# A change to a kernel

A Trainium2 kernel in raw Bass. Each change is traced through the code before it is run; then its result is given, and at the end why.

## The inputs

From the reference program:

~~~python
D_MODEL = 1024
BATCH = 1
SEQ = 512
DEPTH = 2
N_EVEN = (DEPTH + 1) // 2
N_ODD = DEPTH // 2
GLA_HEADS = 4
GLA_DK = 64
GLA_DV = 128
GLA_GATE_RANK = 16
GLA_GATE_TAU = 16.0
GLA_CHUNK = 64
DSA_HEADS = 4
DSA_HEAD_DIM = 128
IDX_HEADS = 8
IDX_DIM = 64
DSA_TOPK = 256
POOL_WINDOWS = (2, 4, 8, 16)
POOL_GROUPS = 4
POOL_CH = 128
SB_HEADS = 4
SB_HEAD_DIM = 128
BLOCK_Q = 128
ROPE_THETA = 10000.0
NORM_EPS = 1e-6
D_FF = ((8 * D_MODEL + 3 * 256 - 1) // (3 * 256)) * 256
AB_SPLITS = (GLA_HEADS * GLA_DK, GLA_HEADS * GLA_DK, GLA_HEADS * GLA_DV, GLA_GATE_RANK,
             GLA_HEADS * GLA_DV,
             DSA_HEADS * DSA_HEAD_DIM, DSA_HEADS * DSA_HEAD_DIM, DSA_HEADS * DSA_HEAD_DIM,
             IDX_HEADS * IDX_DIM, IDX_DIM, IDX_HEADS)
AB_IN = sum(AB_SPLITS)
D_MIX_AB = GLA_HEADS * GLA_DV + DSA_HEADS * DSA_HEAD_DIM
CD_SPLITS = (POOL_GROUPS * POOL_CH, SB_HEADS * SB_HEAD_DIM, SB_HEADS * SB_HEAD_DIM,
             SB_HEADS * SB_HEAD_DIM)
def setup_inputs(seed=0):
    out = dict(first_inputs(seed))
    for name, value in second_inputs(seed + 1).items():
        if name != "x":
            out[name + "_2"] = value
    for name, value in third_inputs(seed + 2).items():
        if name != "x":
            out[name + "_3"] = value
    return out
def setup_inputs(seed=0):
    import zlib
    import numpy as np
    out = dict(_drawn_inputs(seed))
    spreads = {}
    factors = {'gla_gate_b': 8.0,
     'dsa_q_norm': 3.217,
     'dsa_k_norm': 3.867,
     'ctx_3': 8.0,
     'c_ctx_3': 8.0,
     'b_mod_3': 8.0,
     'g_pre_mix_3': 7.602,
     'g_post_mix_3': 7.729,
     'g_pre_mlp_3': 7.663,
     'g_post_mlp_3': 8.0,
     'ret_decay_logit_3': 8.0,
     'sgu_w_s_3': 3.231,
     'sgu_b_s_3': 8.0,
     'sgu_norm_3': 8.0,
     'w_branch_a_3': 3.412,
     'w_branch_b_3': 3.709}
    for name, (base, spread) in spreads.items():
        noise = np.random.default_rng([zlib.crc32(name.encode()), seed]).standard_normal(out[name].shape)
        drawn = base * np.exp(spread * noise) if base else spread * noise
        out[name] = __import__('jax').numpy.asarray(drawn.astype(out[name].dtype))
    for name, factor in factors.items():
        out[name] = (out[name] * factor).astype(out[name].dtype)
    return out
~~~

## The kernel

This version passes the check below. Parts that the changes do not touch are left out, as marked.

~~~python
from contextlib import ExitStack, contextmanager
import numpy as np
import concourse.bass as bass
from concourse import mybir
F32 = mybir.dt.float32
F32R = mybir.dt.float32r
I32 = mybir.dt.int32
ALU = mybir.AluOpType
ACT = mybir.ActivationFunctionType
AX = mybir.AxisListType
P = 128
S = 512
D = 1024
KD = D // P
# ... lines 15 to 24 left out
RING = 4
SLOT = 8 * P
ADA_RING = 4
POOL = 58
SPLIT_RING = 2
ACT_ROWS = 8
TRIG = (12, 13, 10, 11)
FIRST_ROWS = (0, 2, 4, 6, 8, 14, 16, 18, 20, 22, 24, 26, 28, 34, 36, 38)
# ... lines 33 to 83 left out
def late_constants():
# ... lines 85 to 89 left out
    cols = np.tile(np.arange(64, dtype=np.float32), S // 64)
    freqs = (np.float32(10000.0) ** (-np.arange(32, dtype=np.float32) / 32)).astype(np.float32)
    ang = np.concatenate([rows[:, None] * freqs, cols[:, None] * freqs], axis=-1).astype(np.float64).T
# ... lines 93 to 105 left out
VECTORS = [
    ("mix_norm", 2 * D), ("ffn_norm", 2 * D), ("ada_b", 2 * 6 * D), ("gla_gate_b", 256), ("gla_out_norm", P),
    ("dsa_q_norm", P), ("dsa_k_norm", P), ("pool_scale", 4 * P), ("sb_q_norm", P), ("sb_k_norm", P),
    ("norm_mix_2", 2 * D), ("norm_ffn_2", 2 * D), ("norm_final_2", D), ("m_conv_w_2", 4 * D), ("m_conv_b_2", D),
    ("m_head_norm_2", D), ("c_b_in_2", 2 * D), ("c_dw_w_2", CONV * D), ("c_dw_b_2", D), ("c_ln_g_2", D),
    ("c_ln_b_2", D), ("c_b_out_2", D), ("f_conv_w_2", 2 * 3 * 2 * FF), ("f_conv_b_2", 2 * 2 * FF),
    ("b_mod_3", 6 * D), ("g_pre_mix_3", D), ("g_post_mix_3", D), ("g_pre_mlp_3", D), ("g_post_mlp_3", D),
# ... lines 113 to 118 left out
STAGES = [
    ("iq", "feat", 4, 8), ("ik", "feat", 1, 8), ("dv", "tok", 4, 8), ("gv", "tok", 4, 8), ("gq", "feat", 2, 8),
# ... lines 121 to 148 left out
def projection_keys():
    keys = []
    for name, kind, tiles, _ in STAGES:
        keys += [(name, t) for t in range(tiles)]
        if name == "ik":
            keys += [("iw", t) for t in range(NB)] + [("glow", 0)]
        if name == "mqk":
# ... lines 156 to 162 stand in the diff
    for t in range(1, 10):
        k += [("stat_d", t - 1)] if t <= 8 else []
        k += [("rot_d", t - 2)] if t >= 2 else []
    k += [("kdt", t) for t in range(2)] + [("att", h) for h in range(4)]
    units = [(b, h) for b in range(NB) for h in range(4)]
# ... lines 168 to 172 left out
    k += [("ss", 1), ("bc", 1), ("ss", 2), ("bc", 2)]
    k += [("stat_s", t) for t in range(8)] + [("z", 0, j) for j in range(NB)]
    for slot in range(SB_SLOTS):
# ... lines 176 to 180 left out
    k += [("ss", 3), ("bc", 3), ("ss", 4), ("bc", 4)]
    k += [("acol", 0)]
    for slot in range(10):
# ... lines 184 to 190 left out
    k += [("ss", 5), ("bc", 5), ("ss", 6), ("bc", 6), ("ssc", 0), *(("dw", t) for t in range(KD)), ("lnm", 0), ("lnv", 0), ("ss", 7), ("bc", 7)]
    k += [("ss", 8), ("ss", 9), ("bc", 9), ("bc", 8)]
# ... lines 193 to 198 left out
    k += [("ssy", 0), ("ss", 10), ("bc", 10), ("ssy", 1)]
# ... lines 200 to 226 left out
class Ring:
    def __init__(self, banks, full, empty, keys):
        self.banks, self.full_sem, self.empty_sem = banks, full, empty
        self.number = {key: n for n, key in enumerate(keys)}
# ... lines 231 to 236 left out
    def filled(self, key):
        return self.full_sem, self.number[key] + 1
    def emptied(self, key):
        n = self.number[key]
        return self.empty_sem[n % RING], n // RING + 1
class Chip:
    def __init__(self, nc, ctx, dram):
        self.dram = dram
        def sb(name, shape, dt=F32):
            return ctx.enter_context(nc.sbuf_tensor(name, shape, dt))
        def sem(name):
            return ctx.enter_context(nc.semaphore(name))
# ... lines 249 to 252 left out
        with ExitStack() as rows:
            self.ada = rows.enter_context(nc.sbuf_tensor("ada_ring", [P, (ADA_RING - 1) * D], F32))
            self.cond = rows.enter_context(nc.sbuf_tensor("cond", [P, 2 * D], F32))
        self.late_r = sb("late_rounded", [P, (ADA_RING + 1) * D], F32R)
        self.sq_const = sb("squares", [P, len(SQUARES) * P])
        self.other = sb("others", [P, sum(v.shape[1] for v in other_constants().values())])
        self.vec = sb("vectors", [P, NV])
# ... lines 260 to 263 left out
        self.mod = sb("mod", [P, 4 * 48])
        self.gain = sb("gain", [P, 9 * 8])
        self.acc = sb("ada_acc", [P, 8])
        self.small = sb("small", [P, 208])
# ... lines 268 to 276 left out
        with ExitStack() as mlstm:
            mlstm.enter_context(nc.sbuf_tensor("below_m_lo", [P, (KD + 36) * S], F32))
# ... lines 279 to 285 left out
        self.sgu_w = self.cond[:, 3 * S:4 * S]
        self.sgu_b = self.cond[:, 2 * S:3 * S]
        banks = [ctx.enter_context(nc.psum_tensor(n, [P, RING, S], F32)) for n in ("proj_banks", "mix_banks")]
        self.proj = Ring(banks[0], sem("proj_full"), [sem(f"proj_empty{i}") for i in range(RING)], projection_keys())
        self.mix = Ring(banks[1], sem("mix_full"), [sem(f"mix_empty{i}") for i in range(RING)], mixing_keys())
        self.landed = [sem(f"w_landed{i}") for i in range(RING)]
        self.first_rows = [sem(f"first_row{i}") for i in range(len(FIRST_ROWS))]
        self.ada_landed = [sem(f"ada_landed{i}") for i in range(ADA_RING)]
# ... lines 294 to 300 stand in the diff
            "p_head", "hm_ready", "hsq_ready", "den_abs", "u_ready", "u_centred", "u_sq", "u_normed", "u_act",
            "x_ready", "r_normed", "ctx_sq", "ctx_scaled", "hc_ready", "final_sq", "final_summed", "final_sum", "vs_var", "vs_std", "vs_ready", "lg_abs", "lg_ready", "table_arg", "table_ready",
            "pr_ready", "sgu_ready", "merged", "relu_ready", "mlp_raw", "mlp_hi", "mlp_mid", "y_sq", "y_summed", "out_ready", "out_stored",
        )}
        self.first_chunk, n = {}, 0
        self.first_split, m = {}, 0
        for s in STAGES:
            self.first_chunk[s[0]] = n
# ... lines 309 to 312 left out
    def T(self, i, n=1):
        return self.pool[:, i * S:(i + n) * S]
    def X(self, k):
        return self.x[:, k * S:(k + 1) * S]
    def H(self, k):
        return self.h[:, k * S:(k + 1) * S]
    def ada_slot(self, row):
        q = row % ADA_RING
        if q < ADA_RING - 1:
            return self.ada[:, q * D:(q + 1) * D]
        return self.cond[:, D:2 * D] if row < 80 else self.T(56, 2)
    def ada_has_landed(self, row):
        return self.ada_landed[row % ADA_RING], 16 * (row // ADA_RING + 1)
    def last_mid(self, n, raw=None, rows=None):
        raw, rows = raw or self.relu_raw, rows or self.ada
# ... lines 328 to 332 left out
    def late_tile(self, i):
        src = self.ada if i < 4 else self.cond
        return src[:, (i % 4) * S:(i % 4 + 1) * S]
# ... lines 336 to 357 left out
    def ctx(self, k):
        return self.ada[:, k * CTX:(k + 1) * CTX]
    def q_scale(self, h):
        return self.small[:, 192 + NB * h:192 + NB * (h + 1)]
    def k_scale(self, h):
        return self.small[:, 176 + NB * h:176 + NB * (h + 1)]
    def ctx_square(self, k):
        return self.cond[:, k * CTX:(k + 1) * CTX]
# ... lines 366 to 369 left out
    def m_limit(self, h):
        return self.cond[:, (h % 2) * S:(h % 2 + 1) * S]
    def m_floor(self, h):
        return self.cond[:, (2 + h % 2) * S:(3 + h % 2) * S]
# ... lines 374 to 390 left out
    def const(self, name):
        at = 0
        for k, v in other_constants().items():
            if k == name:
                return self.other[:, at:at + v.shape[1]]
            at += v.shape[1]
        raise KeyError(name)
    def v(self, name, k=0, n=1):
        return self.vec[:, VCOL[name] + k:VCOL[name] + k + n]
    def m(self, layer, part, k=0, n=1):
        at = 48 * layer + 8 * part + k
        return self.mod[:, at:at + n]
    def g(self, use, k=0, n=1):
        return self.gain[:, 8 * use + k:8 * use + k + n]
    def slot(self, chunk):
        i = chunk % RING
        return self.w[:, i * SLOT:(i + 1) * SLOT]
# ... lines 408 to 415 left out
    def link(self, ins):
        self.done(ins, self.chain)
    def done(self, ins, sem):
        ins.then_inc(sem, 1)
        self.eng.wait_ge(sem, self.next(sem))
# ... lines 421 to 425 left out
MODULATED = {0: (0, 0, 0, 1), 1: (1, 0, 3, 2), 2: (2, 1, 0, 3), 3: (3, 1, 3, 4), 9: (4, 2, 0, 6), 10: (5, 2, 3, 7)}
NORM_OF = {stage: r for r, stage in NORM_AFTER.items()}
PLAIN = {4: ("norm_mix_2", 0), 5: ("norm_ffn_2", 0), 6: ("norm_mix_2", 8), 7: ("norm_ffn_2", 8)}
PLAIN_SPLIT = (4, 5, 7)
SQ0, RSTD = 44, 54
def stat_count(norm):
    return norm if norm < 9 else norm - 1
def h_count(norm, k):
# ... lines 434 to 444 stand in the diff
    for stage in STAGES:
        name, kind, tiles, kt = stage
        first, total = c.first_chunk[name], chunks_of(stage)
        if kt == FT:
            split = c.first_split[name]
            with sp.Fori(0, 2) as i:
                for q in range(12):
                    sp.wait_ge(s["w_split"], i * 12 + (split + q - RING + 1))
                    w = pieces(kt)[q % 3] * P
                    src = d["w_" + name][bass.ds(i * 4 + q // 3, 1)].rearrange("o p f -> p (o f)")[:, (q % 3) * SLOT:(q % 3) * SLOT + w]
                    sp.dma_start(c.slot(first + q)[:, 0:w], src).then_inc(c.landed[(first + q) % RING], 16)
            continue
        looped = kind in ("loop", "branch")
# ... lines 458 to 465 stand in the diff
            use0 = proj.number[(name, 0)]
            with sp.Fori(1, total // RING) as i:
                for q in range(RING):
                    if kind == "branch":
                        if q < 3:
                            sp.wait_ge(s["w_split"], 3 * (i - 1) + (c.first_split[name] + q + 1))
                        else:
                            sp.wait_ge(proj.full_sem, 6 * (i - 1) + (use0 + 6))
                    elif name in SPLIT:
                        sp.wait_ge(s["w_split"], RING * (i - 1) + (c.first_split[name] + q + 1))
                    else:
                        sp.wait_ge(proj.full_sem, use0 + (RING // per) * (i - 1) + q // per + 1)
                    sp.dma_start(c.slot(first + q), d["w_" + name][bass.ds(i * RING + q, 1)].rearrange("o p f -> p (o f)")) \
                        .then_inc(c.landed[(first + q) % RING], 16)
    for k in range(KD):
        sp.wait_ge(s["out_ready"], k + 1)
        sp.dma_start(d["out"][k * P:(k + 1) * P, :], c.X(k)).then_inc(s["out_stored"], 16)
    sp.wait_ge(s["out_stored"], 16 * KD)
def chunk_use(c, chunk):
    name = [s[0] for s in STAGES if c.first_chunk[s[0]] <= chunk][-1]
    if name in SPLIT and (name != "br" or (chunk - c.first_chunk[name]) % 4 < 3):
        n = chunk - c.first_chunk[name]
        return c.sem["w_split"], c.first_split[name] + (n if name != "br" else 3 * (n // 4) + n % 4) + 1
    _, kind, tiles, kt = STAGE[name]
    n = chunk - c.first_chunk[name]
# ... lines 491 to 498 left out
def gpsimd_program(nc, pool, c):
    d, s = c.dram, c.sem
    row = lambda ap: ap.partition_broadcast(P)
    pool.dma_start(c.cond[:, 0:D], row(d["c"])).then_inc(s["c_loaded"], 16)
    for dst, src in (
        (c.T(31).bitcast(I32), row(d["positions"])),
        (c.wsmall[:, :], d["w_small"]), (c.gate_up[:, :], d["gla_gate_up"]), (c.m_bias[:, :], d["m_bias"]),
    ):
        pool.dma_start(dst, src).then_inc(s["setup"], 16)
    def modulation(first, count):
        dram = first + len(FIRST_ROWS)
        for q in range(ADA_RING):
            if first > 0:
                pool.wait_ge(s["ada_used"], first + q - ADA_RING + 1)
            pool.dma_start(c.ada_slot(first + q), d["ada"][dram + q]).then_inc(c.ada_landed[q], 16)
        with pool.Fori(1, count // ADA_RING) as i:
            for q in range(ADA_RING):
# ... lines 516 to 523 stand in the diff
    ):
        pool.dma_start(dst, src).then_inc(s["late"], 16)
    pool.wait_ge(s["gla_ready"], 2)
    modulation(32, 48)
    pool.wait_ge(*c.proj.filled(("up0", 2 * FT - 1)))
    pool.dma_start(c.pool_w, d["pool_w"]).then_inc(s["pool_loaded"], 16)
    pool.wait_ge(s["ada_used"], 80)
    pool.dma_start(c.cond[:, 0:D], row(d["c_3"])).then_inc(s["cond_loaded"], 16)
    pool.dma_start(c.cond[:, D:2 * D], row(d["c_ctx_3"])).then_inc(s["cond_loaded"], 16)
    modulation(80, 48)
    pool.wait_ge(s["m_lo_ready"], KD)
    pool.dma_start(c.ada[:, 0:KD * CTX].rearrange("p (k t) -> p k t", k=KD), d["ctx"].rearrange("(k p) t -> p k t", p=P)).then_inc(s["ctx_loaded"], 16)
    pool.wait_ge(*c.proj.filled(("dn2", 7)))
    for t in range(KD):
        for n, k in enumerate(range(CONV - PE_TAPS[t], CONV)):
# ... lines 539 to 542 left out
    pool.wait_ge(*c.mix.filled(("ss", 9)))
# ... lines 544 to 548 left out
def tensor_program(nc, pe, c):
    s, proj, mix, T, H = c.sem, c.proj, c.mix, c.T, c.H
    mm = nc.tensor.matmul
    def open_bank(ring, key):
        pe.wait_ge(*ring.may_fill(key))
        return ring.bank(key)
    def feature_tile(name, t, rhs, n=S, ready=None):
        bank = open_bank(proj, (name, t))
        per = pieces(STAGE[name][3])
        k = 0
        for q, size in enumerate(per):
            chunk = c.first_chunk[name] + t * len(per) + q
            pe.wait_ge(*c.chunk_landed(chunk))
            for i in range(size):
                if ready is not None:
                    pe.wait_ge(*ready(k))
                last = mm(bank[:, 0:n], c.slot(chunk)[:, i * P:(i + 1) * P], rhs(k), start=k == 0, stop=k == sum(per) - 1)
                k += 1
        last.then_inc(proj.full_sem, 1)
    def first_pair(name, r, lo):
        split0 = c.first_split[name]
        keep_clock(open_bank(proj, (name, 0)))
        for k in range(KD):
            pe.wait_ge(s["h_rounded"], 8 * SPLIT_NORMS.index(r) + k + 1)
            w = slice(k * P, (k + 1) * P)
# ... lines 574 to 579 left out
        for t in range(2):
            for k in range(KD):
                pe.wait_ge(s["h_ready"], h_count(r, k))
                last = mm(proj.bank((name, t)), c.hi(split0 + t)[:, k * P:(k + 1) * P], lo(k), start=False, stop=k == KD - 1)
            last.then_inc(proj.full_sem, 1)
    def pair_step(name, k, hi, lo, first=0):
        split0, w = c.first_split[name], slice(k * P, (k + 1) * P)
        for t in range(2):
            bank = open_bank(proj, (name, t)) if k == first else proj.bank((name, t))
            if k == first:
# ... lines 590 to 594 left out
    def split_loop(name, hi, lo, ready, norm=None, started=False):
# ... lines 596 to 598 left out
        def four_tiles(i, first=0):
            for j in range(first, 4):
# ... lines 601 to 603 left out
                for q, size in enumerate(per):
                    n = j * len(per) + q
                    pe.wait_ge(s["w_split"], i * (4 * len(per)) + (split0 + n + 1))
                    for b in range(size):
                        if j == 0 and ready is not None and ready(k) is not None:
                            pe.wait_ge(*ready(k))
# ... lines 610 to 625 left out
        bank, n = open_bank(proj, (name, t)), c.first_split[name] + t
# ... lines 627 to 650 left out
    def token_tiles(name, part, lhs, toks=4, between=None):
        for q in range(4):
            chunk = c.first_chunk[name] + 4 * part + q
# ... lines 654 to 664 left out
    def sum_squares(key, ready, tile, count, n=S, first=0, end=None):
        bank = open_bank(mix, key) if first == 0 else mix.bank(key)
        for k in range(first, end or count):
            pe.wait_ge(*ready(k))
            last = mm(bank[:, 0:n], c.square("ones"), tile(k), start=k == 0, stop=k == count - 1)
        if end is None:
# ... lines 671 to 677 left out
    def norm(r):
        n = stat_count(r)
        if r > 0:
            keep_clock(open_bank(mix, ("ss", r)))
# ... lines 682 to 690 left out
        if r > 0:
            keep_clock(open_bank(mix, ("bc", r)))
        pe.wait_ge(s["rstd_ready"], r + 1)
        spread_rows(r, 1)
    def row_sums(r, squares, first, last):
        bank = (open_bank(mix, ("ss", r)) if first else mix.bank(("ss", r)))[0:4, 0:P]
        for j in range(NB):
            ins = mm(bank, c.const("pick")[:, 4 * j:4 * j + 4], squares[:, j * P:(j + 1) * P], start=first and j == 0,
# ... lines 699 to 701 left out
    def spread_rows(r, at):
        bank = open_bank(mix, ("bc", r))
        for j in range(NB):
            last = mm(bank[:, j * P:(j + 1) * P], c.const("sel")[0:4, j * P:(j + 1) * P], T(RSTD)[0:4, at * P:(at + 1) * P], start=True, stop=True)
        last.then_inc(mix.full_sem, 1)
    def swap(key, name, src):
        mm(open_bank(mix, key), c.square(name), src, start=True, stop=True).then_inc(mix.full_sem, 1)
    def h_ready(r):
        return lambda k: (s["h_ready"], h_count(r, k))
    def h_tok(k, t):
        return c.h[:, k * S + t * P:k * S + (t + 1) * P]
# ... lines 713 to 724 stand in the diff
                bank = open_bank(proj, ("iw", n))
                for k in range(KD):
                    last = mm(bank[:, 0:8], h_tok(k, n), c.wsmall[:, 32 * k + 16:32 * k + 24], start=k == 0, stop=k == 7)
                last.then_inc(proj.full_sem, 1)
            bank = open_bank(proj, ("glow", 0))
            for k in range(KD):
                last = mm(bank[0:16, :], c.wsmall[:, 32 * k:32 * k + 16], H(k), start=k == 0, stop=k == 7)
            last.then_inc(proj.full_sem, 1)
    def value_half(n):
        q, half = n // 2, n % 2
        chunk = c.first_chunk["dv"] + q
        pe.wait_ge(*c.chunk_landed(chunk))
        for t in range(2 * half, 2 * half + 2):
# ... lines 738 to 742 left out
    pe.wait_ge(s["iq_ready"], 5)
# ... lines 744 to 757 left out
    for name in ("gq", "gk"):
        for t in range(STAGE[name][2]):
            feature_tile(name, t, H)
    def gla_transpose(t):
        if t == 0:
            pe.wait_ge(s["gla_ready"], 2)
        bank = open_bank(mix, ("kdt", t))
# ... lines 765 to 767 left out
    def gla_scores(h):
        bank, r = open_bank(mix, ("att", h)), 64 * (h % 2)
        for n in range(NB):
            w = slice(n * P, (n + 1) * P)
# ... lines 772 to 775 left out
        bank = open_bank(mix, ("kv", t, e))
# ... lines 777 to 782 left out
    def gla_values(h):
# ... lines 784 to 786 left out
        bank = open_bank(mix, ("o", h))
        for n in range(NB):
            w = slice(n * P, (n + 1) * P)
# ... lines 790 to 797 left out
        bank = proj.bank(("gr", t)) if half else open_bank(proj, ("gr", t))
# ... lines 799 to 830 left out
    for t in range(10):
# ... lines 832 to 842 left out
        if 2 <= t <= 5:
            pe.wait_ge(s["head_normed"], t - 1)
# ... lines 845 to 858 left out
    pe.wait_ge(s["head_roped"], 8)
# ... lines 860 to 898 left out
    def stick_scores(h):
        pe.wait_ge(s["head_normed"], 4 + h + 1)
# ... lines 901 to 904 left out
    def stick_sums(h):
        pe.wait_ge(s["sp_ready"], h + 1)
        sp = T(34 + 3 * (h % 2), 3)
# ... lines 908 to 919 left out
        bank = open_bank(mix, ("sb", h))
# ... lines 921 to 930 left out
        if slot in SB_SCORES:
            stick_scores(SB_SCORES[slot])
        if slot in SB_SUMS:
            stick_sums(SB_SUMS[slot])
        if slot in SB_VALUES:
# ... lines 936 to 944 left out
        bank, squares = open_bank(mix, ("stat_s", t - 1)), T(20 + (t - 1) % 2)
# ... lines 946 to 972 left out
        bank = open_bank(proj, key)
# ... lines 974 to 978 left out
    bank = open_bank(mix, ("acol", 0))
    for j in range(NB):
        last = nc.tensor.transpose(bank[:, 4 * j:4 * j + 4], T(29)[0:4, j * P:(j + 1) * P], c.square("ident")[0:4, 0:4])
# ... lines 982 to 1039 left out
        bank = open_bank(mix, ("dw", t - 1))
# ... lines 1041 to 1073 left out
    for t in range(9):
        if t < 8:
            if t == 0:
                pe.wait_ge(s["h_ready"], h_count(9, KD - 1))
# ... lines 1078 to 1082 left out
    pe.wait_ge(s["head_roped"], 16)
# ... lines 1084 to 1118 left out
        bank = open_bank(mix, ("four", t))
# ... lines 1120 to 1124 left out
        bank = open_bank(mix, ("sgu", t))
# ... lines 1126 to 1135 left out
    with pe.Fori(0, 4) as i:
        for j in range(12):
# ... lines 1138 to 1151 left out
            at = (0, 4, 6)[g - 3]
            for k, src in enumerate(srcs):
                last = mm(proj.banks[:, u % RING, :], c.slot(ch)[:, (at + k) * P:(at + k + 1) * P], src,
# ... lines 1155 to 1161 left out
    sum_squares(("ssy", 1), lambda k: (s["y_summed"], KD - 2) if k == 0 else proj.emptied(("dnr", KD - 1)), lambda k: H((4, y_square(KD - 1))[k]), 2)
ATT = (16, 20, 21, 9)
TRI = (0, 512, 896, 1152, 1280)
RP = (24, 25, 26, 53, 54, 55)
MIXED_M = 12
def scalar_program(nc, act, c):
    s, proj, mix, T, H, X = c.sem, c.proj, c.mix, c.T, c.H, c.X
    st = Steps(act, s["act_chain"])
    def f(out, in_, func, **kw):
        return nc.scalar.activation(out, in_, func, **kw)
    def copy_out(ring, key, dst, func=ACT.Copy, rows=P, n=S, **kw):
        act.wait_ge(*ring.filled(key))
        st.last(f(dst, ring.bank(key)[0:rows, 0:n], func, **kw), ring.emptied(key))
    eps = c.const("eps")
    def root(key, dst, count, n=S):
        copy_out(mix, key, dst, ACT.Sqrt, n=n, scale=1.0 / count, bias=eps)
    def round_h(r, k):
        act.wait_ge(s["h_raw"], 8 * PLAIN_SPLIT.index(r) + k + 1)
        st.done(f(c.norm_hi(r, k), H(k), ACT.Copy), s["h_rounded"])
    def round_chunk(name, n):
        split, chunk = c.first_split[name] + n, c.first_chunk[name] + n
# ... lines 1183 to 1189 left out
    def round_ahead(name, i, j):
        split, chunk = c.first_split[name] + j + SPLIT_RING, c.first_chunk[name] + j + SPLIT_RING
        act.wait_ge(c.landed[chunk % RING], i * 16 + 16 * (chunk // RING + 1))
        st_round(f(c.hi(split), c.slot(chunk), ACT.Copy))
    def round_down(layer):
        for n in range(SPLIT_RING, 3 * KD):
# ... lines 1196 to 1202 left out
            if layer == 3 and n >= 3 * KD - KD:
                k = n - 3 * KD + KD
                act.wait_ge(s["ctx_scaled"], k + 1)
                st.done(f(c.ctx(k), c.ctx(k), ACT.Identity, scale=c.g(6, k), bias=c.m(3, 0, k)), s["hc_ready"])
# ... lines 1207 to 1212 left out
            if k == KD - 1:
                prepare(NORM_OF[name])
            square(NORM_OF[name], k)
    def set_table(func):
# ... lines 1217 to 1223 stand in the diff
            act.wait_ge(s["x_ready"], KD + k + 1)
        st.done(f(T(SQ0 + k), X(k), ACT.Square), s["sq_ready"])
        if r == 8:
            st.done(f(H(k), X(k), ACT.Square, scale=c.v("norm_final_2", k)), s["final_sq"])
# ... lines 1228 to 1231 left out
    def norm(r):
# ... lines 1233 to 1235 left out
                    prepare(r)
                square(r, k)
        act.wait_ge(*mix.filled(("ss", r)))
        ins = f(T(RSTD)[0:4, 0:P], mix.bank(("ss", r))[0:4, 0:P], ACT.Sqrt, scale=1.0 / D, bias=eps[0:4, :])
# ... lines 1240 to 1246 stand in the diff
                round_h(r, k)
    def final_norms():
        act.wait_ge(s["final_sum"], 1)
        both = T(RSTD)[0:4, 2 * P:3 * P]
        f(both, both, ACT.Sqrt, scale=1.0 / D, bias=c.const("eps_squared")[0:4, :]).then_inc(s["final_sum"], 1)
        f(T(RSTD)[0:4, 0:P], mix.bank(("ss", 8))[0:4, 0:P], ACT.Sqrt, scale=1.0 / D, bias=eps[0:4, :]).then_inc(mix.emptied(("ss", 8))[0], 1)
        shift_and_round(9)
    def shift_and_round(r):
        use, layer, part, ready = MODULATED[r]
        act.wait_ge(s["mod_ready"], ready)
        for k in range(KD):
            act.wait_ge(s["xn_ready"], 8 * list(MODULATED).index(r) + k + 1)
            if r in SPLIT_NORMS:
                st.done(f(c.norm_hi(r, k), H(k), ACT.Identity, bias=c.m(layer, part, k)), s["h_rounded"])
            else:
                f(H(k), H(k), ACT.Identity, bias=c.m(layer, part, k)).then_inc(s["h_ready"], 1)
    def head_stat(ring, key, raw, sq, scale=1.0):
# ... lines 1264 to 1270 stand in the diff
    act.wait_ge(s["constants"], 16 * 2)
    norm(0)
# ... lines 1273 to 1282 stand in the diff
        copy_out(proj, ("iw", n), c.small[:, 8 + 8 * n:16 + 8 * n], n=8, scale=(8 ** -0.5) * (64 ** -0.5))
    copy_out(proj, ("glow", 0), T(53)[0:16, :], rows=16)
    n = 0
    for b in range(1, NB):
        for h in range(8):
            if n >= 2:
                act.wait_ge(s["idx_used"], n - 1)
            copy_out(mix, ("idx", b, h), T(20 + n % 2)[:, 0:P * (b + 1)], ACT.Relu, n=P * (b + 1))
            n += 1
    for t in range(4):
        copy_out(proj, ("dv", t), T(34 + t))
    for t in range(2):
        act.wait_ge(*mix.filled(("gate", t)))
        f(T(54 + t), mix.bank(("gate", t)), ACT.Identity, bias=c.v("gla_gate_b", t))
        st.last(f(T(56 + t), mix.bank(("gate", t)), ACT.Abs, bias=c.v("gla_gate_b", t)), mix.emptied(("gate", t)))
    st.link(f(T(56, 2), T(56, 2), ACT.Exp, scale=-1.0))
    st.done(f(T(56, 2), T(56, 2), ACT.Ln, bias=c.const("one")), s["gate_ready"])
    for t in range(4):
        copy_out(proj, ("gv", t), T(30 + t))
    for t in range(2):
        copy_out(proj, ("gq", t), T(26 + t), scale=64 ** -0.5)
    for t in range(2):
        copy_out(proj, ("gk", t), T(28 + t))
    for n in range(2, 4):
        trig(n)
    for t in range(2):
        act.wait_ge(s["span_ready"], t + 1)
# ... lines 1310 to 1313 left out
        last = T(56 + t).rearrange("p (n c) -> p n c", c=CHUNK)[:, :, CHUNK - 1:CHUNK]
        st.done(f(c.small[:, 40 + 8 * t:48 + 8 * t].unsqueeze(2), last, ACT.Exp, scale=1 / 16), s["decay_ready"])
    for t in range(9):
        if 2 <= t < 4:
            act.wait_ge(s["head_normed"], t - 1)
# ... lines 1319 to 1326 left out
    for t in range(2):
        copy_out(mix, ("kdt", t), T(14 + t))
# ... lines 1329 to 1331 left out
    def gla_evict(key):
# ... lines 1333 to 1335 left out
        if kind == "stat_o":
            copy_out(mix, ("stat_o", 0), T(52)[:, 0:P], ACT.Sqrt, n=P, scale=1.0 / P, bias=eps)
        if kind == "gr" and key[2] == 1:
            copy_out(proj, ("gr", t), T(22 + t))
    units = [(b, h) for b in range(NB) for h in range(4)]
    for n in range(len(units) + 2):
        if n < 16:
# ... lines 1343 to 1345 left out
            st.done(f(z, z, ACT.Exp, scale=c.q_scale(h)[:, b:b + 1], bias=c.small[:, 56 + n % 2:57 + n % 2],
                      accum_out=c.small[:, 58 + n % 2:59 + n % 2]), s["p_ready"])
# ... lines 1348 to 1386 left out
    for t in range(9):
        if t < 8:
            if 2 <= t < 4:
                act.wait_ge(s["head_normed"], 4 + t - 1)
# ... lines 1391 to 1409 left out
        st.link(f(l, l, ACT.Exp, scale=-1.0))
        st.done(f(l, l, ACT.Ln, bias=c.const("one")), s["z_ready"])
# ... lines 1412 to 1418 left out
    for slot in range(SB_SLOTS):
# ... lines 1420 to 1426 left out
        if slot in SB_SCORES:
            softplus_parts(SB_SCORES[slot])
        if slot in SB_SUMS:
            stick_weights(SB_SUMS[slot])
        if slot in SB_VALUES:
# ... lines 1432 to 1467 left out
    def round_head(h):
        for k in range(2):
            act.wait_ge(s["mixed"], 4 + 2 * h + k + 1)
            f(c.mout_hi(2 * h + k), H(2 * h + k), ACT.Copy).then_inc(s["m_hi"], 1)
    for slot in range(12):
# ... lines 1473 to 1542 left out
    for k in range(KD):
        act.wait_ge(s["u_normed"], k + 1)
        st.done(f(H(k), T(11 + k), ACT.Silu, scale=c.v("c_ln_g_2", k), bias=c.v("c_ln_b_2", k)), s["u_act"])
        f(c.cout_hi(k), H(k), ACT.Copy).then_inc(s["u_hi"], 1)
# ... lines 1547 to 1563 left out
    for t in range(8):
        if t >= 2:
            act.wait_ge(s["head_roped"], 8 + t - 1)
# ... lines 1567 to 1573 left out
        for n, (at, width) in enumerate(TABLES):
# ... lines 1575 to 1607 left out
    def gate_tiles(i, last=False):
# ... lines 1609 to 1624 left out
    gate_tiles(3, last=True)
# ... lines 1626 to 1636 left out
    def relu_tiles(i, last=False):
# ... lines 1638 to 1646 left out
    for k in range(KD):
# ... lines 1648 to 1653 left out
        f(H(y_square(k)), c.late_tile(k), ACT.Square).then_inc(proj.emptied(("dnr", k))[0], 1)
# ... lines 1655 to 1674 left out
TAPS_BEFORE = [sum(PE_TAPS[:t]) for t in range(KD + 1)]
PAD = S + CONV - 1
def diagonal(c, t, n):
    at = (TAPS_BEFORE[t] + n) * P
# ... lines 1679 to 1684 left out
def vector_program(nc, dve, c):
    s, proj, mix, T, H, X, small = c.sem, c.proj, c.mix, c.T, c.H, c.X, c.small
    st = Steps(dve, s["dve_chain"])
    v = nc.vector
    def tt(out, a, b, op):
        return v.tensor_tensor(out, a, b, op)
# ... lines 1691 to 1696 left out
    def ada_row(row, cond, column):
        dve.wait_ge(*c.ada_has_landed(row))
        w = c.ada_slot(row)
        v.tensor_tensor_reduce(w, w, cond, 1.0, 0.0, ALU.mult, ALU.add, column).then_inc(s["ada_used"], 1)
# ... lines 1701 to 1705 left out
    def add_bias(layer, first, n, bias, at):
        cols = c.mod[:, 48 * layer + first:48 * layer + first + n]
        st.link(tt(cols, cols, c.v(bias, at + first, n), ALU.add))
# ... lines 1709 to 1720 left out
    def inverse_root(r):
        dve.wait_ge(*mix.emptied(("ss", r)))
        st.done(v.reciprocal(T(RSTD)[0:4, P:2 * P], T(RSTD)[0:4, 0:P]), s["rstd_ready"])
# ... lines 1724 to 1734 left out
    def scale_tiles(r):
        dve.wait_ge(*mix.filled(("bc", r)))
        rstd = mix.bank(("bc", r))
        for k in range(KD):
            if r in MODULATED:
                st.done(stt(H(k), X(k), c.g(MODULATED[r][0], k), rstd, ALU.mult, ALU.mult), s["xn_ready"])
            else:
                name, at = PLAIN[r]
                ins = stt(H(k), X(k), c.v(name, at + k), rstd, ALU.mult, ALU.mult)
                if r in SPLIT_NORMS:
                    st.done(ins, s["h_raw"])
                else:
                    ins.then_inc(s["h_ready"], 1)
                    dve.wait_ge(s["h_ready"], h_count(r, k))
        dve.sem_inc(*mix_release(mix, ("bc", r)))
        if r in SPLIT_NORMS:
            for k in range(KD):
                dve.wait_ge(s["h_rounded"], 8 * SPLIT_NORMS.index(r) + k + 1)
                hi = c.norm_hi(r, k).bitcast(F32)
                if r in MODULATED:
                    use, layer, part, _ = MODULATED[r]
                    ins = stt(c.norm_lo(r, k), H(k), c.m(layer, part, k), hi, ALU.add, ALU.subtract)
                else:
                    ins = tt(c.norm_lo(r, k), H(k), hi, ALU.subtract)
                ins.then_inc(s["h_ready"], 1)
                dve.wait_ge(s["h_ready"], h_count(r, k))
    def rest_chunk(name, n):
        split, chunk = c.first_split[name] + n, c.first_chunk[name] + n
# ... lines 1763 to 1765 left out
    def rest_ahead(name, i, j):
        split, chunk = c.first_split[name] + j + SPLIT_RING, c.first_chunk[name] + j + SPLIT_RING
# ... lines 1768 to 1775 left out
    def residual(stage, gate=None, bias=None, after=None):
        r = [r for r in NORM_AFTER if NORM_AFTER[r] == stage][0]
        for k in range(KD):
# ... lines 1779 to 1787 left out
            elif bias is not None:
                ins = stt(X(k), proj.bank(key), bias(k), X(k), ALU.add, ALU.add)
# ... lines 1790 to 1796 left out
    def rotation_table(n):
# ... lines 1798 to 1800 left out
        st.link(ts(T(42), T(41), 1 / (2 * np.pi), ALU.mult, phase / (2 * np.pi), ALU.add))
        st.link(ts(T(42), T(42), ROUND, ALU.add, ROUND, ALU.subtract))
        st.link(stt(out, T(42), -TURN[0], T(41), ALU.mult, ALU.add))
        st.link(stt(out, T(42), -TURN[1], out, ALU.mult, ALU.add))
        st.link(stt(out, T(42), -TURN[2], out, ALU.mult, ALU.add))
# ... lines 1806 to 1821 stand in the diff
        rotation_table(n)
    dve.wait_ge(s["trig_ready"], 2)
    st.link(ts(T(13), T(13), c.const("sign_i"), ALU.mult))
    def rotate(key, dst, src, cos, sin, tmp, sem):
        dve.wait_ge(*mix.filled(key))
        st.last(tt(tmp, mix.bank(key), sin, ALU.mult), mix.emptied(key))
        st.link(tt(dst, src, cos, ALU.mult))
        st.done(tt(dst, dst, tmp, ALU.add), sem)
    for t in range(5):
        rotate(("rot_i", t), T(t), T(5 + t), T(12), T(13), T(31), s["iq_ready"])
# ... lines 1832 to 1834 left out
    for b in range(1, NB):
# ... lines 1836 to 1838 left out
        for h in range(8):
            rel, w = T(20 + n % 2), small[:, 8 + 8 * b + h:9 + 8 * b + h]
            dve.wait_ge(*mix.emptied(("idx", b, h)))
            if h == 0:
                st.link(ts(score[:, 0:P * b], rel[:, 0:P * b], w, ALU.mult))
                st.done(stt(score[:, P * b:width], rel[:, P * b:width], w, c.square("causal_neg"), ALU.mult, ALU.add), s["idx_used"])
            else:
                st.done(stt(score[:, 0:width], rel[:, 0:width], w, score[:, 0:width], ALU.mult, ALU.add), s["idx_used"])
            n += 1
    top8 = small[:, 120:128]
# ... lines 1849 to 1858 left out
    dve.wait_ge(s["gate_ready"], 1)
    for t in range(2):
# ... lines 1861 to 1866 left out
        st.done(tt(g.rearrange("p (n c) -> p n c", c=CHUNK), bn[:, :, CHUNK - 1:CHUNK].broadcast_to([P, NCH, CHUNK]),
                   bn, ALU.subtract), s["span_ready"])
# ... lines 1869 to 1871 left out
    for t in range(2):
        dve.wait_ge(s["decay_ready"], t + 1)
# ... lines 1874 to 1877 left out
        st.done(tt(T(26 + t), T(26 + t), e[3], ALU.mult), s["gla_ready"])
# ... lines 1879 to 1972 left out
    def ada_in_loop(i, q, layer, ctx):
# ... lines 1974 to 1981 left out
        v.tensor_tensor_reduce(w, w, c.cond[:, 0:D], 1.0, 0.0, ALU.mult, ALU.add, c.acc[:, q:q + 1]).then_inc(s["ada_used"], 1)
        dve.wait_ge(s["ada_used"], i * 4 + row + 1)
    def ada_columns(i, layer, ctx):
        done = 11 * (layer - 1)
        for n in range(2 if ctx else 1):
            to = 48 * layer if n == 0 else 3 * 48
            v.tensor_copy(c.mod[:, bass.ds(i * 4 + to, 4)], c.acc[:, 4 * n:4 * n + 4]).then_inc(s["ada_copied"], 1)
# ... lines 1989 to 2037 left out
    def pooled(g):
        dve.wait_ge(*proj.emptied(("cu", g)))
        src = T(g)
        for n in range(g + 1):
            sh, dst = 2 ** n, T(4 + n % 2)
            st.link(tt(dst[:, sh:S], src[:, sh:S], src[:, 0:S - sh], ALU.add))
            st.link(v.tensor_copy(dst[:, 0:sh], src[:, 0:sh]))
            src = dst
# ... lines 2046 to 2062 left out
    def softplus(h):
        z, sp = T(28 + 3 * (h % 2), 3)[:, 0:TRI[4]], T(34 + 3 * (h % 2), 3)[:, 0:TRI[4]]
# ... lines 2065 to 2083 left out
    for slot in range(SB_SLOTS):
        if slot < 8:
            rest_s(8 + slot + SPLIT_RING)
        if slot in SB_SUMS:
            stick_left(SB_SUMS[slot])
        if slot in SB_SOFT:
            softplus(SB_SOFT[slot])
        if slot in SB_VALUES:
# ... lines 2092 to 2108 left out
        bank = proj.bank(("mqk", t))
# ... lines 2110 to 2171 left out
    for slot in range(12):
# ... lines 2173 to 2283 left out
    def final_norms():
        both = T(RSTD)[0:4, 2 * P:3 * P]
        dve.wait_ge(*mix.filled(("ss", 9)))
        st.link(ts(both, mix.bank(("ss", 8))[0:4, 0:P], EPS, ALU.mult))
        tt(both, both, mix.bank(("ss", 9))[0:4, 0:P], ALU.add).then_inc(s["final_sum"], 1)
        dve.wait_ge(s["final_sum"], 2)
        dve.sem_inc(*mix_release(mix, ("ss", 9)))
        st.done(v.reciprocal(T(RSTD)[0:4, 3 * P:4 * P], both), s["rstd_ready"])
        dve.wait_ge(*mix.emptied(("ss", 8)))
        st.done(v.reciprocal(T(RSTD)[0:4, P:2 * P], T(RSTD)[0:4, 0:P]), s["rstd_ready"])
        scale_tiles(9)
        dve.wait_ge(*mix.filled(("bc", 8)))
        for k in range(KD):
            st.done(stt(X(k), X(k), c.v("norm_final_2", k), mix.bank(("bc", 8)), ALU.mult, ALU.mult), s["x_ready"])
        dve.sem_inc(*mix_release(mix, ("bc", 8)))
# ... lines 2299 to 2308 left out
    own, before, after = (T(at, 2)[:, 0:width] for at, width in TABLES)
# ... lines 2310 to 2352 left out
    for t in range(2):
        key = ("sgu", t)
        dve.wait_ge(*mix.filled(key))
        for g in range(2):
            r = slice(64 * g, 64 * g + 64)
            bias = c.sgu_b[r, (2 * t + g) * P:(2 * t + g + 1) * P].unsqueeze(1).broadcast_to([64, NB, P])
# ... lines 2359 to 2366 left out
    def branch_tiles(i, last=False):
        for n in range(2):
# ... lines 2369 to 2377 left out
            for g in range(3):
# ... lines 2379 to 2381 left out
                dst = out if g == 0 else T(30)
                tt(dst, proj.banks[:, u % RING, :], T(24 + 3 * n + g), ALU.mult).then_inc(proj.empty_sem[u % RING], 1)
# ... lines 2384 to 2394 left out
    branch_tiles(3, last=True)
    def post_norm(stage, r, y, at, gain, sem):
# ... lines 2397 to 2400 left out
        for k in range(KD):
            st.link(stt(y(at + k), y(at + k), c.g(gain, k), T(RSTD), ALU.mult, ALU.mult))
            st.done(tt(X(k), X(k), y(at + k), ALU.add), sem)
# ... lines 2404 to 2406 left out
    def square_tiles(i, last=False):
        for j in range(4):
# ... lines 2409 to 2416 left out
            at = i * (4 * S)
# ... lines 2418 to 2475 left out
def lay_out(a):
# ... lines 2477 to 2502 left out
    small = np.concatenate([ab[:, 1024:1040], ab[:, 3664:3672], mw[:, 3072:3080]], 1)
# ... lines 2504 to 2531 left out
~~~

## The check

Each version is built for the chip and then run in the instruction-level simulator with its race detector on. The run must end, and the outputs must be finite and agree with the reference within bounds. A version can fail by a data race, a semaphore race, a deadlock, NaN or inf, wrong values, a read of memory that it has not written, or a refusal by the build. The simulator fills memory that was never written with NaN and refuses most reads of bytes that still belong to an earlier tile.

## Change 1, to the kernel above

~~~diff
--- before.py
+++ after.py
@@ -156,7 +156,7 @@
             keys += [("mi", 0), ("mf", 0)]
     return keys
 def mixing_keys():
-    k = [("ss", 0), ("bc", 0)]
+    k = [("ss", 0), ("bc", 0), ("shifts", 0)]
     k += [("rot_i", t) for t in range(5)]
     k += [("idx", b, h) for b in range(1, NB) for h in range(8)]
     k += [("gate", t) for t in range(2)]
@@ -294,7 +294,7 @@
         self.sem = {n: sem(n) for n in (
             "x_loaded", "c_loaded", "constants", "squares_in", "setup", "late", "pool_loaded", "dft_loaded", "cond_loaded", "ctx_loaded", "late_tables", "act_chain", "dve_chain",
             "sq_summed", "rstd_ready", "cond_ready", "pos_ready", "trig_ready", "ada_used", "ada_copied", "ada_first", "mod_ready", "sq_ready", "xn_ready", "h_ready",
-            "iq_ready", "idx_used", "gate_ready", "span_ready", "decay_ready", "gla_ready", "head_normed", "head_roped",
+            "x_rest_loaded", "shift_ready", "iq_ready", "idx_used", "gate_ready", "span_ready", "decay_ready", "gla_ready", "head_normed", "head_roped",
             "state_ready", "gla_var", "gr_ready", "mixed", "max_ready", "p_ready", "pn_ready",
             "gla_hi", "gla_lo", "dsa_hi", "pool_hi", "sb_hi", "m_hi", "m_lo_ready", "u_hi", "u_lo", "merged_hi", "merged_lo", "pooled", "z_ready", "k_scaled", "sp_ready", "lw_ready", "w_ready", "wneg_ready",
             "diag_ready", "convolved", "conv_init", "conv_act", "mid_raw", "mid_rounded", "mid_ready", "w_rounded", "w_split", "w_used", "h_raw", "h_rounded", "m_gate", "m_rows", "m_guard", "e_arg", "e_ready",
@@ -434,11 +434,12 @@
     return 8 * (norm if norm < 8 else norm - 1) + k + 1
 def sync_program(nc, sp, c):
     d, s = c.dram, c.sem
-    for dst, src in ((c.other, d["others"]), (c.vec, d["vectors"])):
-        sp.dma_start(dst[:, :], src).then_inc(s["constants"], 16)
-    sp.dma_start(c.x[:, :].rearrange("p (k t) -> p k t", k=KD), d["x"].rearrange("(k p) t -> p k t", p=P)).then_inc(s["x_loaded"], 16)
-    for r in range(ACT_ROWS, len(FIRST_ROWS)):
-        sp.dma_start(c.T(FIRST_ROWS[r], 2), d["ada"][r]).then_inc(c.first_rows[r], 16)
+    sp.dma_start(c.other[:, :], d["others"]).then_inc(s["constants"], 16)
+    for half in range(2):
+        k = slice(half * KD // 2, (half + 1) * KD // 2)
+        sp.dma_start(c.x[:, :].rearrange("p (k t) -> p k t", k=KD)[:, k, :], d["x"].rearrange("(k p) t -> p k t", p=P)[:, k, :]) \
+            .then_inc(s[("x_loaded", "x_rest_loaded")[half]], 16)
+    sp.dma_start(c.vec[:, :], d["vectors"]).then_inc(s["constants"], 16)
     proj = c.proj
     def load(stage, n, chunk):
         sp.dma_start(c.slot(chunk), d["w_" + stage][n]).then_inc(c.landed[chunk % RING], 16)
@@ -458,8 +459,13 @@
         for n in range(RING if looped else total):
             if first + n >= RING:
                 sp.wait_ge(*chunk_use(c, first + n - RING))
+            if RING <= first + n < RING + 3:
+                sp.wait_ge(*c.mix.filled(("shifts", 0)))
             load(name, n, first + n)
             if first + n == 1:
+                for r in range(ACT_ROWS):
+                    sp.dma_start(c.T(FIRST_ROWS[r], 2), d["ada"][r]).then_inc(c.first_rows[r], 16)
+            if first + n == 3:
                 sp.dma_start(c.sq_const[:, :], d["squares"]).then_inc(s["squares_in"], 16)
         if looped:
             per = len(pieces(kt))
@@ -516,8 +522,8 @@
                 pool.wait_ge(s["ada_used"], i * ADA_RING + (first + q - ADA_RING + 1))
                 pool.dma_start(c.ada_slot(first + q), d["ada"][bass.ds(i * ADA_RING + (dram + q), 1)].rearrange("o p f -> p (o f)")) \
                     .then_inc(c.ada_landed[q], 16)
+    pool.wait_ge(c.first_rows[-1], 16)
     pool.wait_ge(c.first_rows[ACT_ROWS - 1], 16)
-    pool.wait_ge(c.first_rows[-1], 16)
     modulation(0, 32)
     for dst, src in (
         (c.sgu_norm[:, :], row(d["sgu_norm"])), (c.small[:, 0:8], row(d["decay"])),
@@ -713,12 +719,20 @@
     pe.wait_ge(s["constants"], 16 * 2)
     norm(0)
     pe.wait_ge(s["squares_in"], 16)
-    for t in range(6):
-        if t < 5:
-            feature_tile(*(("iq", t) if t < 4 else ("ik", 0)), H, ready=h_ready(0))
-        if t >= 1:
-            pe.wait_ge(*proj.emptied(("iq", t - 1) if t < 5 else ("ik", 0)))
-            swap(("rot_i", t - 1), "swap32", T(5 + t - 1))
+    for t in range(3):
+        feature_tile("iq", t, H, ready=(lambda k: (s["xn_ready"], k + 1)) if t == 0 else None)
+    pe.wait_ge(s["shift_ready"], 1)
+    bank = open_bank(mix, ("shifts", 0))
+    for t in range(3):
+        for k in range(KD):
+            last = mm(bank[:, t:t + 1], c.slot(c.first_chunk["iq"] + t)[:, k * P:(k + 1) * P], c.m(0, 0, k), start=k == 0, stop=k == KD - 1)
+    last.then_inc(mix.full_sem, 1)
+    feature_tile("iq", 3, H, ready=h_ready(0))
+    for t in range(1, 6):
+        if t == 4:
+            feature_tile("ik", 0, H)
+        pe.wait_ge(*proj.emptied(("iq", t - 1) if t < 5 else ("ik", 0)))
+        swap(("rot_i", t - 1), "swap32", T(5 + t - 1))
         if t == 4:
             pe.wait_ge(s["setup"], 16 * 4)
             for n in range(NB):
@@ -1217,7 +1231,7 @@
         st.link(f(c.small[:, 160:161], eps, func))
     def square(r, k):
         if r == 0:
-            act.wait_ge(s["x_loaded"], 16)
+            act.wait_ge(s["x_loaded" if k < KD // 2 else "x_rest_loaded"], 16)
         elif r in NORM_AFTER:
             act.wait_ge(*proj.emptied((NORM_AFTER[r], k)))
         else:
@@ -1240,7 +1254,7 @@
         ins.then_inc(mix.emptied(("ss", r))[0], 1)
         if r in SPLIT_UP:
             round_chunk(SPLIT_UP[r], 1)
-        if r in MODULATED:
+        if r in MODULATED and r > 0:
             shift_and_round(r)
         elif r in SPLIT_NORMS:
             for k in range(KD):
@@ -1264,7 +1278,7 @@
         act.wait_ge(*ring.filled(key))
         f(raw, ring.bank(key), ACT.Copy, scale=scale)
         st.last(f(sq, ring.bank(key), ACT.Square), ring.emptied(key))
-    for r in range(ACT_ROWS):
+    for r in range(ACT_ROWS, len(FIRST_ROWS)):
         act.dma_start(T(FIRST_ROWS[r], 2), c.dram["ada"][r]).then_inc(c.first_rows[r], 16)
     act.wait_ge(s["c_loaded"], 16)
     st.done(f(c.cond[:, 0:D], c.cond[:, 0:D], ACT.Silu), s["cond_ready"])
@@ -1273,10 +1287,18 @@
     def trig(n):
         act.wait_ge(s["pos_ready"], n + 1)
         st.done(f(T(TRIG[n]), T(TRIG[n]), ACT.Sin), s["trig_ready"])
+    act.wait_ge(s["shift_ready"], 1)
+    act.wait_ge(*proj.filled(("iq", 2)))
+    for k in range(KD):
+        f(H(k), H(k), ACT.Identity, bias=c.m(0, 0, k)).then_inc(s["h_ready"], 1)
+    shifts = c.small[:, 176:179]
+    copy_out(mix, ("shifts", 0), shifts, n=3)
+    act.wait_ge(s["setup"], 16 * 4)
+    for t in range(3):
+        copy_out(proj, ("iq", t), T(5 + t), ACT.Identity, bias=shifts[:, t:t + 1])
     for n in range(2):
         trig(n)
-    act.wait_ge(s["setup"], 16 * 4)
-    for t in range(5):
+    for t in range(3, 5):
         key = ("iq", t) if t < 4 else ("ik", 0)
         copy_out(proj, key, T(5 + t))
     for n in range(NB):
@@ -1806,16 +1828,20 @@
         if phase:
             st.link(ts(out, out, phase, ALU.add))
         st.done(ts(out, out, 3.1415925, ALU.min, -3.1415925, ALU.max), s["pos_ready"])
+    def first_rows(first, end):
+        for r in range(first, end):
+            dve.wait_ge(c.first_rows[r], 16)
+            at = FIRST_ROWS[r]
+            st.link(v.tensor_tensor_reduce(T(at, 2), T(at, 2), c.cond[:, 0:D], 1.0, 0.0, ALU.mult, ALU.add, c.mod[:, r:r + 1]))
     dve.wait_ge(s["cond_ready"], 1)
-    for r, at in enumerate(FIRST_ROWS):
-        if r == len(FIRST_ROWS) - 2:
-            inverse_root(0)
-        dve.wait_ge(c.first_rows[r], 16)
-        st.link(v.tensor_tensor_reduce(T(at, 2), T(at, 2), c.cond[:, 0:D], 1.0, 0.0, ALU.mult, ALU.add, c.mod[:, r:r + 1]))
+    first_rows(ACT_ROWS, len(FIRST_ROWS))
     dve.wait_ge(s["constants"], 16 * 2)
-    add_bias(0, 0, 16, "ada_b", 0)
+    add_bias(0, 8, 8, "ada_b", 0)
     gains(0, 0, 1, "mix_norm", 0)
     norm(0)
+    first_rows(0, ACT_ROWS)
+    cols = c.mod[:, 0:8]
+    st.done(tt(cols, cols, c.v("ada_b", 0, 8), ALU.add), s["shift_ready"])
     dve.wait_ge(s["setup"], 16 * 4)
     st.link(v.tensor_copy(T(40), T(31).bitcast(I32)))
     for n in range(2):
~~~

### Trace

1. Hunks in diff order.
 - `mixing_keys`: adds `("shifts", 0)` as mix fill 2.
 - Semaphores: adds `x_rest_loaded` and `shift_ready`.
 - Sync: `others`, then two halves of `x`, then `vectors`; ada rows 8..15 leave this queue.
 - Sync weight loop: chunks 4..6 wait for `("shifts", 0)`; rows 0..7 go after chunk 1, `squares` after chunk 3.
 - Pool: two `first_rows` waits swap.
 - Tensor: iq 0..2 on the unshifted H, a shift product into the shifts bank, iq 3 on the shifted H, then the swaps.
 - Scalar `square`: per-half x semaphore. Scalar `norm`: no shift for r = 0. Row DMAs: 8..15.
 - Scalar after `trig`: shifts H, evicts shifts into `small[:, 176:179]`, evicts iq 0..2 with a bias.
 - Vector: rows 8..15, bias and gain, `norm(0)`, rows 0..7, `shift_ready`. The call `inverse_root(0)` is deleted.

2. Mix ring. Fills are ss0 = 0, bc0 = 1, shifts = 2, rot_i 0..4 = 3..7. With RING = 4, shifts takes bank 2 and rot_i 0 takes bank 3. rot_i 1 takes bank 0 and needs ss0's release, which scalar's `ins.then_inc(mix.emptied(("ss", r))[0], 1)` gives. rot_i 3, fill 6, reuses bank 2 after `copy_out(mix, ("shifts", 0), shifts, n=3)`. Later numbers are looked up by key through `self.number`, so the printed users follow the move.

3. x halves. `slice(0, 4)` goes to `x_loaded` and `slice(4, 8)` to `x_rest_loaded`. `square(0, k)` picks by `k < KD // 2`, so k = 3 waits on the first and k = 4 on the second, each for 16. A DMA's full increment of 16 means that its data landed, as the Trainium skill's DMA page states. `constants` still gets two DMAs and every printed wait asks for 32, so a partial count passes nothing. This hunk closes.

4. Weight slots. Do chunks 4..6 overwrite slots 0..2 while the shift product reads them? Chunk 4 waits for iq 0's fill through `chunk_use`, then `sp.wait_ge(*c.mix.filled(("shifts", 0)))`. That increment sits on the last of the 24 shift matmuls, and the skill's tensor page says matmuls complete in program order. Slots 0..2 are safe. Chunk 7 waits for iq 3 alone, which suffices because the shift product uses only tiles 0..2. Could that wait stop a needed transfer? Rows 0..7 are issued after chunk 1 and squares after chunk 3, both ahead of chunk 4, so no cycle arises there.

5. Row tiles. Rows 0..7 occupy T(0..9) and T(14..19); rows 8..15 occupy T(20..29) and T(34..39). Scalar's iq evictions into T(5), T(6), T(7) come after `act.wait_ge(s["shift_ready"], 1)`, which vector posts after reducing all of rows 0..7. Squares T(44..51), RSTD T(54) and positions T(31) are disjoint. Each row has its own semaphore, so the changed issuing engine keeps the pairing with `dve.wait_ge(c.first_rows[r], 16)`. Pool's two waits are both still present.

6. H in place. PE's iq 0..2 read H after `xn_ready` counts 1..8. Scalar waits for `proj.filled(("iq", 2))` before rewriting H, so all three tiles have read it. iq 3 waits for `h_ready(0)` per k. The products agree: HW + shift·W equals (H + shift)W, and the bias is `shifts[:, t:t + 1]`, a [P, 1] operand. ik 0 needs proj bank 0, released by iq 0's eviction.

7. Vector columns. Rows 8..15 fill `mod[:, 8:16]`; `add_bias(0, 8, 8, "ada_b", 0)` touches exactly these with bias columns 8..15. Rows 0..7 fill `mod[:, 0:8]`, biased by the `shift_ready` instruction. Part 1 is the scale, part 0 the shift read by `c.m(0, 0, k)`. Legal and complete.

8. The removed call. Before, at r = 14, vector ran `inverse_root(0)`:
 `dve.wait_ge(*mix.emptied(("ss", r)))` and
 `st.done(v.reciprocal(T(RSTD)[0:4, P:2 * P], T(RSTD)[0:4, 0:P]), s["rstd_ready"])`.
 This adds one to `rstd_ready` and writes columns P..2P of RSTD. Does anything else do so for norm 0? Vector's `norm` body lies in lines left out, but the diff does not alter it: scalar's last hunk ends with offset 22, and this hunk's header goes from 1806 to 1828, the same 22.

9. Could that unchanged `norm(0)` already call `inverse_root(0)`? Then the passing code would have called it twice and `rstd_ready` would be 2 after norm 0. PE's `pe.wait_ge(s["rstd_ready"], r + 1)` for r = 1 asks for 2, so it would be met before norm 1's reciprocal, and `spread_rows(1, 1)` would read RSTD columns P..2P unordered with it. The passing version has no such race, and the final norms add exactly two for norms 8 and 9, consistent with one increment per norm. So the explicit call was norm 0's only one, unless an unseen guard tests for an earlier call.

10. Consequence. PE runs `norm(0)`: it sums squares, scalar takes the root and releases ss0, then PE waits for `rstd_ready` >= 1. Vector, having finished rows 8..15 and the gains, enters `norm(0)` and in `scale_tiles(0)` waits for `mix.filled(("bc", 0))`. bc0 is filled only by `spread_rows`, behind PE's wait. Vector's next `rstd_ready` increment lies behind its own wait. Scalar waits for `shift_ready`, also behind vector. Sync stops at chunk 4 and pool in modulation. No engine can move.

11. Weighing. The ring shift, the slot guard, the in-place H and the row order all close. The lost reciprocal stops the first norm on every schedule, before any shift product or eviction is reached. The forecast is a hang; the remaining doubt is the left-out body of vector's `norm`.

Verdict before the run: it deadlocks (chance of passing: 14 in 100).

### Result

The version deadlocked.

~~~text
DeadlockException: Deadlock detected!
simulate(): machine quiescent with 13 timeline(s) still parked — deadlock:
  Core 0: DVE waits for PE, PE waits for DVE.
  The program has branches, so an instruction said to be still to come may never run.
  Core 0: DVE is stuck at I-12617 (TensorScalarPtr, kernel.py:1718): mix_full (Sem105) is 1 and must be >= 2. PE I-1635 (Matmult, kernel.py:711) would add 1, but comes 4 instructions after I-1631, where PE is stuck; 285 more instructions would add to it.
  Core 0: PE is stuck at I-1631 (EventSemaphore, just before kernel.py:711): rstd_ready (Sem148) is 0 and must be >= 1. DVE I-13648 (Reciprocal, kernel.py:1745) would add 1, but comes 650 instructions after I-12617,
~~~

## Trying a fix

Steps 8 to 10 found this. The DVE waits for `mix_full` 2, fill `("bc", 0)`, with only `("ss", 0)` counted, and the PE waits for `rstd_ready` 1. A repair can supply `inverse_root(0)` before the vector's `norm(0)`; the message's last line is cut.

~~~diff
--- before.py
+++ after.py
@@ -1839,4 +1839,5 @@
     add_bias(0, 8, 8, "ada_b", 0)
     gains(0, 0, 1, "mix_norm", 0)
+    inverse_root(0)
     norm(0)
     first_rows(0, ACT_ROWS)
~~~

The scalar releases `("ss", 0)` without needing the vector's norm, so the reciprocal runs, `rstd_ready` becomes 1 and the PE can fill `("bc", 0)`. The count then matches later waits of `r + 1`, as in the passing version. The new path after the first norm has never run: the shift product, the in-place H and the columns `small[:, 176:179]` could hide a second fault, though the printed waits order them. Chance of passing: 86 in 100.

The patched version passed the check.

The run confirms that the restored call frees the first norm and that the rest of the change then passes in the simulator; the patched version was not run on a chip. The patch cures the fault: it returns a lost producer and adds no wait between engines beyond those of the old call, though the call now comes after all the rows that precede the norm, the bias and the gains in the vector's queue. It keeps every hunk of the change, though no run tested any of them alone.

## Why change 1 failed

The rule comes from the code: the increment that a wait needs must not stand behind another engine's wait that only the first engine can satisfy, by an increment that it issues after its own wait. Before the change the row loop called `inverse_root(0)` at `r == len(FIRST_ROWS) - 2`, ahead of the vector's `norm(0)`, and that kept the rule. A chip would hang too (not run): the Trainium skill's hang page names unsatisfiable semaphore waits as a cause.

The trace in hindsight. The forecast was right, and by the real cause. Steps 8 and 10 decided it, and both hold. Step 9 rested on the left-out body of the vector `norm`, inferring from the passing version's counts that it holds no call for norm 0; `rstd_ready` at 0 shows that none came before the wait. The patched version keeps the ring shift, slot guard, in-place H and split columns, so its simulator pass supports steps 2 to 7, but settles nothing about a chip.

To carry over. When a loop is split or moved into a helper, list every call inside the old loop, including those under a condition on the index, and check that each one's semaphore increment is still issued before any wait of the same engine that depends on it, directly or through another engine.
